# A change to a kernel

A Trainium2 kernel in Tile. Each change is traced through the code before it is run; then its result is given, and at the end why.

## The inputs

From the reference program:

~~~python
D_MODEL = 1024
BATCH = 1
SEQ = 1024
DEPTH = 2
N_A = DEPTH // 2
N_B = DEPTH - N_A
CHUNK = 64
LEFT_CHUNKS = 8
BAND = (LEFT_CHUNKS + 1) * CHUNK
PAD = LEFT_CHUNKS * CHUNK
D_RNN = D_MODEL
LRU_BLOCKS = 8
LRU_BW = D_RNN // LRU_BLOCKS
CONV_W = 4
LRU_C = 8.0
N_HEADS = 16
HEAD_DIM = D_MODEL // N_HEADS
MAX_REL = 2 * CHUNK
MIN_REL = -(CHUNK - 1)
NREL = MAX_REL - MIN_REL + 1
D_FF = 4 * D_MODEL
EPS = 1e-6
kernel_name = 'yoco_rglru_chunk_relbias_hybrid'
_drawn_inputs = setup_inputs
def setup_inputs(seed: int = 0) -> dict:
    key = jax.random.key(seed)
    ks = jax.random.split(key, 24)
    f32 = jnp.float32
    def nrm(k, shape, fan_in):
        return jax.random.normal(k, shape, f32) * (fan_in ** -0.5)
    def gain(k, shape):
        return 1.0 + 0.05 * jax.random.normal(k, shape, f32)
    x = jax.random.normal(ks[0], (BATCH, SEQ, D_MODEL), f32)
    a_norm = gain(ks[1], (N_A, D_MODEL))
    a_w_in = nrm(ks[2], (N_A, D_MODEL, 2 * D_RNN), D_MODEL)
    a_conv_w = nrm(ks[3], (N_A, CONV_W, D_RNN), CONV_W)
    a_conv_b = 0.01 * jax.random.normal(ks[4], (N_A, D_RNN), f32)
    a_w_gate = nrm(ks[5], (N_A, LRU_BLOCKS, LRU_BW, 2 * LRU_BW), LRU_BW)
    a_b_gate = 0.01 * jax.random.normal(ks[6], (N_A, LRU_BLOCKS, 2 * LRU_BW), f32)
    u = jax.random.uniform(ks[7], (N_A, D_RNN), f32, 0.9, 0.999)
    base = u ** (1.0 / LRU_C)
    a_lambda = jnp.log(base) - jnp.log1p(-base)
    a_w_out = nrm(ks[8], (N_A, D_RNN, D_MODEL), D_RNN)
    kv_norm = gain(ks[9], (D_MODEL,))
    w_kv = nrm(ks[10], (D_MODEL, 2 * N_HEADS * HEAD_DIM), D_MODEL)
    k_norm = gain(ks[11], (HEAD_DIM,))
    b_norm = gain(ks[12], (N_B, D_MODEL))
    b_w_q = nrm(ks[13], (N_B, D_MODEL, N_HEADS * HEAD_DIM), D_MODEL)
    b_q_norm = gain(ks[14], (N_B, HEAD_DIM))
    b_rel_bias = 0.1 * jax.random.normal(ks[15], (N_B, N_HEADS, NREL), f32)
    b_w_o = nrm(ks[16], (N_B, N_HEADS * HEAD_DIM, D_MODEL), N_HEADS * HEAD_DIM)
    mlp_norm = gain(ks[17], (DEPTH, D_MODEL))
    w_up = nrm(ks[18], (DEPTH, D_MODEL, D_FF), D_MODEL)
    w_down = nrm(ks[19], (DEPTH, D_FF, D_MODEL), D_FF)
    return {'x': x, 'a_norm': a_norm, 'a_w_in': a_w_in, 'a_conv_w': a_conv_w,
            'a_conv_b': a_conv_b, 'a_w_gate': a_w_gate, 'a_b_gate': a_b_gate,
            'a_lambda': a_lambda, 'a_w_out': a_w_out, 'kv_norm': kv_norm, 'w_kv': w_kv,
            'k_norm': k_norm, 'b_norm': b_norm, 'b_w_q': b_w_q, 'b_q_norm': b_q_norm,
            'b_rel_bias': b_rel_bias, 'b_w_o': b_w_o, 'mlp_norm': mlp_norm,
            'w_up': w_up, 'w_down': w_down}
def setup_inputs(seed=0):
    import zlib
    import numpy as np
    out = dict(_drawn_inputs(seed))
    spreads = {}
    factors = {'a_b_gate': 8.0,
     'kv_norm': 5.237,
     'k_norm': 8.0,
     'b_norm': 8.0,
     'b_q_norm': 8.0,
     'b_rel_bias': 8.0}
    for name, (base, spread) in spreads.items():
        noise = np.random.default_rng([zlib.crc32(name.encode()), seed]).standard_normal(out[name].shape)
        drawn = base * np.exp(spread * noise) if base else spread * noise
        out[name] = __import__('jax').numpy.asarray(drawn.astype(out[name].dtype))
    for name, factor in factors.items():
        out[name] = (out[name] * factor).astype(out[name].dtype)
    return out
~~~

## The kernel

This version passes the check below. Parts that the changes do not touch are left out, as marked.

~~~python
# ... lines 1 to 3 stand in the diff
from concourse import mybir
from concourse._compat import with_exitstack
from concourse.masks import make_identity
F32 = mybir.dt.float32
F32R = mybir.dt.float32r
AF = mybir.ActivationFunctionType
ALU = mybir.AluOpType
P = 128
T = 1024
D = 1024
NF = 8
H2 = 512
# ... lines 16 to 33 stand in the diff
    tc: tile.TileContext,
    xT: bass.AP,
    w_in: bass.AP,
    w_gate: bass.AP,
    w_out: bass.AP,
    w_kv: bass.AP,
    w_q: bass.AP,
    w_o: bass.AP,
    w_up: bass.AP,
    w_down: bass.AP,
    vecs: bass.AP,
    hnorm: bass.AP,
    relb: bass.AP,
    outT: bass.AP,
):
    nc = tc.nc
    act, dve, pool, pe = nc.scalar, nc.vector, nc.gpsimd, nc.tensor
    cp = ctx.enter_context(tc.tile_pool(name="cp", bufs=1))
    gp = ctx.enter_context(tc.tile_pool(name="gp", bufs=NG))
    sp = ctx.enter_context(tc.tile_pool(name="sp", bufs=NS))
    wp = ctx.enter_context(tc.tile_pool(name="wp", bufs=3))
    tp = ctx.enter_context(tc.tile_pool(name="tp", bufs=12))
    ps1 = ctx.enter_context(tc.tile_pool(name="ps1", bufs=1, space=bass.MemoryType.PSUM))
    dp = ctx.enter_context(tc.tile_pool(name="dp", bufs=1, space=bass.MemoryType.DRAM))
    cnt = [0]
    ring = [0]
    def nm(s):
        cnt[0] += 1
        return f"{s}_{cnt[0]}"
    def gf(s="g"):
        return gp.tile([P, H2], F32, tag="g", name=nm(s))
    def gr(s="r"):
        return gp.tile([P, H2], F32R, tag="g", name=nm(s))
    def sf(w=H2, s="s"):
        return sp.tile([P, w], F32, tag="s", name=nm(s))
    def tiny():
        return tp.tile([P, 1], F32, tag="t", name=nm("t"))
    def bank(tag=None):
        if tag is None:
            tag = ("pj", "tp", "sc", "pj", "tp", "sc", "po", "sc")[ring[0] % 8]
            ring[0] += 1
        return ps1.tile([P, H2], F32, tag=tag, name=nm(tag), bufs=BANKS[tag])
    def hs(h):
        return slice(h * H2, (h + 1) * H2)
    early = [PIN]
    def dma(dst, src):
        ins = nc.sync.dma_start(dst, src)
        if early[0]:
            early[0] -= 1
            tc.keep_in_program_order(ins)
    vec = cp.tile([P, NVEC, NF], F32, name="vec")
    hn = cp.tile([P, 2], F32, name="hn")
    ones = cp.tile([P, P], F32, name="ones")
    pool.memset(ones, 1.0)
    eps = cp.tile([P, 1], F32, name="eps")
    pool.memset(eps, EPS)
    bdiag = cp.tile([P, P], F32R, name="bdiag")
    pool.memset(bdiag.bitcast(F32), 0.0)
    pool.memset(bdiag.bitcast(F32)[0:64, 0:64], 1.0)
    pool.memset(bdiag.bitcast(F32)[64:128, 64:128], 1.0)
    ident = cp.tile([P, P], F32, name="ident")
    make_identity(nc, ident)
    g_kv, g_q = vec[:, V_KVN, :], vec[:, V_BN, :]
    wlist = [(w_in[NF], None, dve)]
    for n in range(1, NF):
        wlist.append((w_in[NF + n], None, dve if n < 3 else pool))
        if n >= LAG:
            wlist.append((w_in[n - LAG], None, pool))
    wlist += [(w_in[n], None, pool) for n in range(NF - LAG, NF)]
    wlist += [(w_out[j], None, dve) for j in range(NF)]
    def mlp_weights(layer):
        for c in range(NCHUNK):
            for m in range(4):
                wlist.append((w_up[layer, c * 4 + m], None, dve))
            for m in range(4):
# ... lines 109 to 128 stand in the diff
        act.activation(wh, raw, AF.Copy)
# ... lines 130 to 137 stand in the diff
        wh, wl = w
        n = len(xs)
        for k in range(n) if span is None else span:
            xh, xl = xs[k][half]
            pe.matmul(ps, lhsT=wh[:, k0 + k, :], rhs=xh, start=k == 0, stop=False)
            pe.matmul(ps, lhsT=wh[:, k0 + k, :], rhs=xl, start=False, stop=False)
            pe.matmul(ps, lhsT=wl[:, k0 + k, :], rhs=xh, start=False, stop=k == n - 1)
    def split(src, gain=None):
        h = gr("h")
        l = gr("l")
        if gain is None:
            act.activation(h, src, AF.Copy)
            dve.tensor_tensor(l, src, h.bitcast(F32), ALU.subtract)
        else:
            act.activation(h, src, AF.Copy, scale=gain)
            dve.scalar_tensor_tensor(l, src, gain, h.bitcast(F32), ALU.mult, ALU.subtract)
        return h, l
    def lnexp():
        tc.keep_in_program_order(act.preload_act_table_set("natural_log_exp_and_others"))
    def newton(r, ssum, n):
        t = sf()
        act.activation(t, r, AF.Square, scale=(0.5 / n) ** 0.5)
        dve.scalar_tensor_tensor(t, ssum, n * EPS, t, ALU.add, ALU.mult)
        dve.scalar_tensor_tensor(r, t, 1.5, r, ALU.subtract, ALU.mult)
    class Norm:
        def __init__(self):
            self.acc = [None, None]
        def add(self, half, x, eng=dve, sq=None):
            q = gf("acc") if self.acc[half] is None else sf()
            if sq is None:
                act.activation(q, x, AF.Square)
            else:
                sq.tensor_tensor(q, x, x, ALU.mult)
            if self.acc[half] is None:
                self.acc[half] = q
            else:
                eng.tensor_tensor(self.acc[half], self.acc[half], q, ALU.add)
        def rneg(self, half):
            s = bank()
            pe.matmul(s, lhsT=ones, rhs=self.acc[half], start=True, stop=True)
            r = gf("rneg")
            act.activation(r, s, AF.Ln, scale=1.0 / D, bias=eps)
            act.activation(r, r, AF.Exp, scale=-0.5)
            newton(r, s, D)
            return r
    lnexp()
    n1 = Norm()
    R = []
    X = [[None, None] for _ in range(NF)]
    xin = [[None, None] for _ in range(NF)]
    for h in range(2):
        for k in range(NF):
            xt = gf("x")
            dma(xt, xT[k, :, hs(h)])
            xin[k][h] = xt
# ... lines 193 to 203 stand in the diff
        n1.add(1, xin[k][1])
    R.append(n1.rneg(1))
    gq = cp.tile([P, 1], F32, name="gq")
    gk = cp.tile([P, 1], F32, name="gk")
    dve.tensor_scalar(gq, hn[:, 0:1], 0.125, None, ALU.mult)
    dve.tensor_scalar(gk, hn[:, 1:2], -1.0, None, ALU.mult)
    lam = vec[:, V_LAM, :]
    sps = cp.tile([P, NF], F32, name="sps")
    sp4 = cp.tile([P, NF], F32, name="sp4")
    sp8 = cp.tile([P, NF], F32, name="sp8")
    e0 = cp.tile([P, NF], F32, name="e0")
    e1 = cp.tile([P, NF], F32, name="e1")
    e2 = cp.tile([P, NF], F32, name="e2")
    dve.tensor_scalar(e0, lam, -1.0, None, ALU.mult)
    dve.tensor_tensor(e1, e0, lam, ALU.max)
    act.activation(e1, e1, AF.Exp, scale=-1.0)
    dve.tensor_scalar(e2, e1, 2.0, None, ALU.add)
    dve.reciprocal(e2, e2)
    dve.tensor_tensor(e1, e1, e2, ALU.mult)
    dve.tensor_tensor(e2, e1, e1, ALU.mult)
    dve.tensor_scalar(sps, e2, 1.0 / 19, 1.0 / 17, ALU.mult, ALU.add)
    for m in (15, 13, 11, 9, 7, 5, 3, 1):
        dve.tensor_tensor(sps, sps, e2, ALU.mult)
        dve.tensor_scalar(sps, sps, 1.0 / m, None, ALU.add)
    dve.scalar_tensor_tensor(sps, sps, 2.0, e1, ALU.mult, ALU.mult)
    dve.scalar_tensor_tensor(sps, e0, 0.0, sps, ALU.max, ALU.add)
    dve.tensor_scalar(sp4, sps, 4.0, None, ALU.mult)
    dve.tensor_scalar(sp8, sps, -8.0, None, ALU.mult)
    def rec_proj(n):
        w = next_w()
        rec = []
        for h in range(2):
            ps = bank()
            mm3(ps, w, 0, X, h)
            rt = sf(H2 + 3, "rec")
            if h == 0:
                dve.memset(rt[:, 0:3], 0.0)
            else:
                dve.tensor_copy(rt[:, 0:3], rec[0][:, H2 : H2 + 3])
            dve.scalar_tensor_tensor(rt[:, 3:], ps, -1.0, R[h], ALU.mult, ALU.mult)
            rec.append(rt)
        graw = wp.tile([P, 2, P], F32, tag="graw", name=nm("graw"), bufs=1)
        dma(graw, w_gate[:, n, :].rearrange("p (a b) -> p a b", a=2))
        gh = wp.tile([P, 2, P], F32R, tag="gh", name=nm("gh"), bufs=2)
        act.activation(gh, graw, AF.Copy)
        gl = wp.tile([P, 2, P], F32R, tag="gl", name=nm("gl"), bufs=2)
        pool.tensor_tensor(gl, graw, gh.bitcast(F32), ALU.subtract)
        return rec, (gh, gl)
    def conv(n, rec):
        c, cs = [], []
        for h in range(2):
            ct = gf("c")
            act.activation(
                ct, rec[h][:, 0:H2], AF.Identity,
                scale=vec[:, V_CW, n : n + 1], bias=vec[:, V_CB, n : n + 1],
            )
            for k in range(1, 4):
                dve.scalar_tensor_tensor(
                    ct, rec[h][:, k : k + H2], vec[:, V_CW + k, n : n + 1], ct, ALU.mult, ALU.add
                )
            c.append(ct)
            cs.append(split(ct))
        return c, cs
    def gates(n, gw, c, cs):
        r, i, t = [], [], []
        for e, dst, vb in ((0, r, V_BR), (1, i, V_BI)):
            for h in range(2):
                ps = bank()
                mm3(ps, gw, e, [cs], h)
                s = gf("sig")
                act.activation(s, ps, AF.Sigmoid, bias=vec[:, vb, n : n + 1])
                dst.append(s)
        for h in range(2):
            tt = gf("tanh")
            act.activation(tt, r[h], AF.Tanh, scale=sp4[:, n : n + 1])
            t.append(tt)
            pool.tensor_tensor(i[h], i[h], c[h], ALU.mult)
        for h in range(2):
            act.activation(r[h], r[h], AF.Exp, scale=sp8[:, n : n + 1])
        return r, i, t
    def lru(r, i, t):
        u, hh = [], []
        for h in range(2):
            q = gf("q")
            dve.tensor_scalar(r[h], r[h], 1.0, None, ALU.add)
            dve.scalar_tensor_tensor(q, t[h], 1.0, r[h], ALU.add, ALU.mult)
            dve.scalar_tensor_tensor(q, q, 4.0, r[h], ALU.subtract, ALU.mult)
            u.append(q)
        for h in range(2):
            act.activation(t[h], t[h], AF.Sqrt, scale=0.25)
        for h in range(2):
            dve.tensor_scalar(r[h], u[h], -0.5, -1.0, ALU.mult, ALU.add)
            dve.scalar_tensor_tensor(t[h], t[h], -1.0, u[h], ALU.mult, ALU.mult)
            pool.tensor_tensor(t[h], t[h], i[h], ALU.mult)
            ht = u[h]
            dve.tensor_tensor_scan(
                ht, r[h], t[h], 0.0 if h == 0 else hh[0][:, H2 - 1 : H2], ALU.mult, ALU.add
            )
            hh.append(ht)
        return hh
    def gelu_gate(n):
        w = next_w()
        for h in range(2):
            ps = bank()
            mm3(ps, w, 0, X, h)
            g = sf()
            dve.scalar_tensor_tensor(g, ps, -1.0, R[h], ALU.mult, ALU.mult)
            act.activation(g, g, AF.Gelu_apprx_tanh)
            dve.tensor_tensor(g, g, HS[n][h], ALU.mult)
            Y[n][h] = split(g)
    HS = [None] * NF
    Y = [[None, None] for _ in range(NF)]
    prev = None
    for n in range(NF + 1):
        if n < NF:
            rec, gw = rec_proj(n)
        if prev is not None:
            rit = gates(n - 1, *prev)
        if n < NF:
            prev = (gw, *conv(n, rec))
# ... lines 324 to 329 left out
    def out_order(j0):
        full = [(j, h) for j in range(j0, NF - 2) for h in range(2)]
        return full + [(j, h) for h in range(2) for j in range(NF - 2, NF)]
    class Out:
        def __init__(self, resid, mg):
            self.resid, self.mg = resid, mg
            self.norm = Norm()
            self.XR = [[None, None] for _ in range(NF)]
            self.XS = [[None, None] for _ in range(NF)]
            self.rr = [None, None]
        def first(self, ps, j, h):
            xo = sf()
            dma(xo, self.resid[j, :, hs(h)])
            xt = gf("xr")
            dve.tensor_tensor(xt, ps, xo, ALU.add)
            self.XR[j][h] = xt
        def last(self, j, h):
            xt = self.XR[j][h]
            self.norm.add(h, xt)
            g = None if self.mg is None else vec[:, V_MN + self.mg, j : j + 1]
            self.XS[j][h] = split(xt, g)
            if j == NF - 1:
                self.rr[h] = self.norm.rneg(h)
        def whole(self, Z, j0):
            ws = {}
            for j, h in out_order(j0):
                if j not in ws:
                    ws[j] = next_w()
                ps = bank()
                mm3(ps, ws[j], 0, Z, h)
                self.first(ps, j, h)
                self.last(j, h)
    def mlp(o, done):
        for c in range(NCHUNK):
            HID = [[None, None] for _ in range(4)]
            for mp in range(2):
                ws = [next_w() for m in range(2)]
                for h, m in ((0, 0), (0, 1), (1, 0), (1, 1)):
                    ps = bank()
                    mm3(ps, ws[m], 0, o.XS, h)
                    z = sf()
                    dve.scalar_tensor_tensor(z, ps, 0.0, o.rr[h], ALU.max, ALU.mult)
                    hh = gr("hid")
                    act.activation(hh, z, AF.Square)
                    pool.tensor_tensor(z, z, z, ALU.mult)
                    hl = gr("hid")
                    dve.tensor_tensor(hl, z, hh.bitcast(F32), ALU.subtract)
                    HID[2 * mp + m][h] = (hh, hl)
            last = c == NCHUNK - 1
            if last:
                order = [(j, h) for jp in range(2) for h in range(2) for j in (2 * jp, 2 * jp + 1)]
                order += [(j, h) for h in range(2) for j in range(4, 8)]
            else:
                order = [(j, h) for j in range(NF) for h in range(2)]
            ws = {}
            for j, h in order:
                if j // 2 not in ws:
                    ws[j // 2] = next_w()
                ps = bank()
                mm3(ps, ws[j // 2], (j % 2) * 4, HID, h)
                x = o.XR[j][h]
                dve.tensor_tensor(x, ps, x, ALU.add)
                if last:
                    done(j, h, x)
    lnexp()
    o1 = Out(xT, 0)
    o1.whole(Y, 0)
    x2d = dp.tile([NF, P, T], F32, name="x2d")
    od = dp.tile([NF, P, T], F32, name="od")
    o2 = Out(None, None)
    def done1(j, h, x):
        dma(x2d[j, :, hs(h)], x)
        o2.XR[j][h] = x
        o2.last(j, h)
    mlp(o1, done1)
# ... lines 405 to 410 stand in the diff
            self.Q = [[None, None], [None, None]]
# ... lines 412 to 506 stand in the diff
            sc = sf(640, "sc")
            mx = 3e38
            qc = slice((i % 4) * P, (i % 4 + 1) * P)
            for kh in range(2):
# ... lines 511 to 636 stand in the diff
            ps = bank()
            xh, xl = OS[NF - 1][h]
            pe.matmul(ps, lhsT=wl7[0][:, j, :], rhs=xh, start=True, stop=False)
            pe.matmul(ps, lhsT=wl7[0][:, j, :], rhs=xl, start=False, stop=False)
            pe.matmul(ps, lhsT=wl7[1][:, j, :], rhs=xh, start=False, stop=True)
            xt = o3.XR[j][h]
            dve.tensor_tensor(xt, ps, xt, ALU.add)
            o3.last(j, h)
    o3.whole(OS, JP)
    def done2(j, h, x):
        dma(outT[j, :, hs(h)], x)
    mlp(o3, done2)
_NAMES = [
    "xT", "w_in", "w_gate", "w_out", "w_kv", "w_q", "w_o", "w_up", "w_down", "vecs", "hnorm", "relb",
]
def _layout(inp):
    import numpy as np
    f = {k: np.asarray(v) for k, v in inp.items()}
    def blocks(w):
        nb = w.shape[1] // P
        return w.reshape(NF, P, nb, P).transpose(2, 1, 0, 3)
    a = {}
# ... lines 659 to 662 left out
    a["w_kv"] = blocks(f["w_kv"])
    a["w_q"] = blocks(f["b_w_q"][0])
# ... lines 665 to 672 left out
    rows = [f["a_norm"][0]] + [f["a_conv_w"][0][k] for k in range(4)] + [f["a_conv_b"][0]]
    rows += [f["a_b_gate"][0][:, :P].reshape(-1), f["a_b_gate"][0][:, P:].reshape(-1), f["a_lambda"][0]]
    rows += [f["kv_norm"], f["b_norm"][0], f["mlp_norm"][0], f["mlp_norm"][1]]
    a["vecs"] = np.stack([r.reshape(NF, P) for r in rows]).transpose(2, 0, 1)
# ... lines 677 to 680 left out
def kernel(**inputs):
    import numpy as np
    import concourse.bacc as bacc
    from concourse.bass_utils import run_bass_kernel_spmd
# ... lines 685 to 687 left out
    for name in _NAMES:
        a = lay[name]
        arrays[f"in_{name}"] = a
        args.append(
            nc.dram_tensor(f"in_{name}", a.shape, mybir.dt.from_np(a.dtype), kind="ExternalInput").ap()
        )
    args.append(nc.dram_tensor("out_0", (NF, P, T), F32, kind="ExternalOutput").ap())
# ... lines 695 to 699 left out
~~~

## The check

Each version is built for the chip and then run in the instruction-level simulator with its race detector on. The run must end, and the outputs must be finite and agree with the reference within bounds. A version can fail by a data race, a semaphore race, a deadlock, NaN or inf, wrong values, a read of memory that it has not written, or a refusal by the build. The simulator fills memory that was never written with NaN and refuses most reads of bytes that still belong to an earlier tile. Tile gives a tile its slot at its first write; tiles of one tag take their slots in the order in which the code first writes them, while other ready work may be reordered; a deadlock over slots is found when the kernel is built.

## Change 1, to the kernel above

~~~diff
--- before.py
+++ after.py
@@ -1,3 +1,4 @@
+import heapq
 from contextlib import ExitStack
 import concourse.bass as bass
 import concourse.tile as tile
@@ -16,18 +17,92 @@
 NH = 16
 HD = 64
 EPS = 1e-6
-NG = 70
-NS = 10
+NG = 67
+NS = 12
 BANKS = {"pj": 2, "tp": 2, "po": 1, "sc": 3}
 LAG = 3
-DEPTH = 2
 PIN = 22
-HEAD = 0
-JP = 4
+START = 38
+SLACK = 4
+ROWS = 2
+FR = 0.8
+LAT = 0.4
+C_DMA = 2.4
+JP = 2
+RAWS = 2
+AHEAD = 1
+ET = mybir.EngineType
+ENG = ()
 NCHUNK = 8
 MASK = 1e30
 V_AN, V_CW, V_CB, V_BR, V_BI, V_LAM, V_KVN, V_BN, V_MN = 0, 1, 5, 6, 7, 8, 9, 10, 11
 NVEC = 13
+def c_act(n):
+    return 0.05 + n * 0.0009
+def c_dve(n):
+    return 0.07 + n * 0.00105
+def c_pool(n):
+    return 0.02 + n * 0.0012
+class Plan:
+    def __init__(self):
+        self.now = self.t = 0.0
+        self.queue, self.count, self.busy = [], 0, {}
+    def use(self, engine, cost):
+        self.busy[engine] = max(self.busy.get(engine, 0.0), self.t) + cost
+        return self.busy[engine] + LAT
+    def pe(self, columns):
+        self.now = max(self.now, self.t) + columns / 2400
+        return self.now + LAT
+    def start(self, chain, t=None):
+        self.count += 1
+        heapq.heappush(self.queue, (max(self.t, self.now) if t is None else t, self.count, chain))
+    def flush(self):
+        while self.queue and self.queue[0][0] <= self.now:
+            self.t, _, chain = heapq.heappop(self.queue)
+            y = next(chain, None)
+            if isinstance(y, float):
+                self.start(chain, y)
+            elif y is not None:
+                y.wait(chain)
+    def idle(self):
+        if not self.queue:
+            return False
+        self.now = max(self.now, self.queue[0][0])
+        return True
+class Flag:
+    def __init__(self):
+        self.at, self.waiting = None, []
+    def is_set(self, t):
+        return self.at is not None and self.at <= t
+    def set(self, t):
+        self.at = t
+        for chain in self.waiting:
+            PLAN[0].start(chain, t)
+    def wait(self, chain):
+        if self.at is None:
+            self.waiting.append(chain)
+        else:
+            PLAN[0].start(chain, max(self.at, PLAN[0].t))
+class Sema:
+    def __init__(self, n):
+        self.times, self.waiting = [0.0] * n, []
+    def free(self, t):
+        return bool(self.times) and min(self.times) <= t
+    def take(self):
+        self.times.remove(min(self.times))
+    def release(self, t):
+        if self.waiting:
+            PLAN[0].start(self.waiting.pop(0), t)
+        else:
+            self.times.append(t)
+    def wait(self, chain):
+        if self.times:
+            t = min(self.times)
+            self.times.remove(t)
+            PLAN[0].start(chain, max(t, PLAN[0].t))
+        else:
+            self.waiting.append(chain)
+PLAN = [None]
 @with_exitstack
 def tile_yoco_rglru_chunk_attention(
     ctx: ExitStack,
@@ -109,20 +184,23 @@
                 wlist.append((w_down[layer, c * 4 + m], None, dve))
     mlp_weights(0)
     for t in range(NF):
-        wlist += [(w_q[t], g_q, pool), (w_kv[t], g_kv, pool), (w_kv[NF + t], g_kv, pool)]
+        wlist += [(w_kv[t], g_kv, pool), (w_q[t], g_q, pool), (w_kv[NF + t], g_kv, pool)]
     wlist += [(w_o[j], None, dve) for j in range(JP)]
     wlist.append((w_o[:, :, NF - 1, :].rearrange("j p m -> p j m"), None, dve))
     wlist += [(w_o[j], None, dve) for j in range(JP, NF)]
     mlp_weights(1)
-    ready = []
+    loading, ready = [], []
     fetched = [0]
     def fetch():
         if fetched[0] == len(wlist):
             return
         src, gain, eng = wlist[fetched[0]]
         fetched[0] += 1
-        raw = wp.tile([P, NF, P], F32, tag="raw", name=nm("raw"), bufs=2)
+        raw = wp.tile([P, NF, P], F32, tag="raw", name=nm("raw"), bufs=RAWS)
         dma(raw, src)
+        loading.append((raw, gain, eng))
+    def prep():
+        raw, gain, eng = loading.pop(0)
         if gain is not None:
             pool.tensor_tensor(raw, raw, gain.unsqueeze(2).broadcast_to([P, NF, P]), ALU.mult)
         wh = wp.tile([P, NF, P], F32R, tag="wh", name=nm("wh"))
@@ -130,8 +208,14 @@
         wl = wp.tile([P, NF, P], F32R, tag="wl", name=nm("wl"))
         eng.tensor_tensor(wl, raw, wh.bitcast(F32), ALU.subtract)
         ready.append((wh, wl))
-    def next_w():
-        while len(ready) < 2 and fetched[0] < len(wlist):
+    def next_w(late=False):
+        while len(ready) < (1 if late else 2) and fetched[0] + len(loading) > 0:
+            if not loading:
+                if fetched[0] == len(wlist):
+                    break
+                fetch()
+            prep()
+        while len(loading) < AHEAD and fetched[0] < len(wlist):
             fetch()
         return ready.pop(0)
     def mm3(ps, w, k0, xs, half, span=None):
@@ -193,11 +277,13 @@
             if h == 0 and k == 0:
                 dma(vec, vecs)
                 fetch()
+                prep()
             X[k][h] = split(xt, vec[:, V_AN, k : k + 1])
             if h == 0:
                 n1.add(h, xt, dve, pool)
             if h == 0 and k == NF - 1:
                 fetch()
+                prep()
                 dma(hn, hnorm)
     R.append(n1.rneg(0))
     for k in range(NF):
@@ -405,6 +491,13 @@
     X, R = o2.XS, o2.rr
     EV, OD = slice(0, 64), slice(64, 128)
     SIDES = ((EV, OD), (OD, EV))
+    SLE = pool
+    KEYS, QUERIES, VALUES = range(3)
+    plan = PLAN[0] = Plan()
+    tps = Sema(BANKS["tp"])
+    scs = Sema(BANKS["sc"])
+    pos = Sema(BANKS["po"])
+    rows = Sema(ROWS)
     class Proj:
         def __init__(self, t):
             self.t = t
@@ -412,95 +505,165 @@
             self.K = [[None, None], [None, None]]
             self.KL = [None, None]
             self.VS = [None, None]
-        def normed(self, q, sh, sl, gain):
+            self.made = {(kind, h): Flag() for kind in range(3) for h in range(2)}
+        def values(self, h, ps):
+            q = gf("q")
+            dve.scalar_tensor_tensor(q, ps, -1.0, R[h], ALU.mult, ALU.mult)
+            yield plan.use("dve", c_dve(H2))
+            yield tps
+            pt = bank("tp")
+            for b in range(4):
+                pe.transpose(pt[:, b * P : (b + 1) * P], q[:, b * P : (b + 1) * P], ident)
+            yield plan.pe(8 * P)
+            pv = pt.rearrange("p (b f) -> p b f", b=4)
+            vs = []
+            for e in range(2):
+                st = gr("vs").rearrange("p (b f) -> p b f", b=4)
+                hi, lo = st[:, :, e * 64 : e * 64 + 64], st[:, :, 64 - e * 64 : 128 - e * 64]
+                src = pv[:, :, e * 64 : e * 64 + 64]
+                act.activation(hi, src, AF.Copy)
+                yield plan.use("act", c_act(256))
+                dve.tensor_tensor(lo, src, hi.bitcast(F32), ALU.subtract)
+                last = plan.use("dve", c_dve(256))
+                vs.append(st)
+            tps.release(last)
+            self.VS[h] = vs
+            self.made[VALUES, h].set(last)
+        def normed(self, kind, h, ps):
+            keys = kind == KEYS
+            q = gf("q")
+            dve.scalar_tensor_tensor(q, ps, -1.0, R[h], ALU.mult, ALU.mult)
+            yield plan.use("dve", c_dve(H2))
+            sh = gr("sh")
+            act.activation(sh, q, AF.Square)
+            plan.use("act", c_act(H2))
+            s = sf()
+            pool.tensor_tensor(s, q, q, ALU.mult)
+            yield plan.use("pool", c_pool(2 * H2))
+            sl = gr("sl")
+            SLE.tensor_tensor(sl, s, sh.bitcast(F32), ALU.subtract)
+            yield plan.use("pool", c_pool(2 * H2)) if SLE is pool else plan.use("dve", c_dve(H2))
+            yield tps
             ss = bank("tp")
             pe.matmul(ss, lhsT=bdiag, rhs=sh, start=True, stop=False)
             pe.matmul(ss, lhsT=bdiag, rhs=sl, start=False, stop=True)
+            yield plan.pe(2 * H2)
             r = gf("hr")
             act.activation(r, ss, AF.Ln, scale=1.0 / HD, bias=eps)
+            yield plan.use("act", c_act(H2))
             act.activation(r, r, AF.Exp, scale=-0.5)
-            newton(r, ss, HD)
-            dve.scalar_tensor_tensor(q, q, gain, r, ALU.mult, ALU.mult)
-        def post(self, kind, h, q, sh, sl):
-            if kind == 2:
-                pt = bank("tp")
-                for b in range(4):
-                    pe.transpose(pt[:, b * P : (b + 1) * P], q[:, b * P : (b + 1) * P], ident)
-                pv = pt.rearrange("p (b f) -> p b f", b=4)
-                vs = []
-                for e in range(2):
-                    st = gr("vs").rearrange("p (b f) -> p b f", b=4)
-                    hi, lo = st[:, :, e * 64 : e * 64 + 64], st[:, :, 64 - e * 64 : 128 - e * 64]
-                    src = pv[:, :, e * 64 : e * 64 + 64]
-                    act.activation(hi, src, AF.Copy)
-                    dve.tensor_tensor(lo, src, hi.bitcast(F32), ALU.subtract)
-                    vs.append(st)
-                self.VS[h] = vs
-                return
-            self.normed(q, sh, sl, gk if kind else gq)
+            yield plan.use("act", c_act(H2))
+            x = sf()
+            act.activation(x, r, AF.Square, scale=(0.5 / HD) ** 0.5)
+            yield plan.use("act", c_act(H2))
+            dve.scalar_tensor_tensor(x, ss, HD * EPS, x, ALU.add, ALU.mult)
+            last = plan.use("dve", c_dve(H2))
+            tps.release(last)
+            yield last
+            dve.scalar_tensor_tensor(r, x, 1.5, r, ALU.subtract, ALU.mult)
+            yield plan.use("dve", c_dve(H2))
+            dve.scalar_tensor_tensor(q, q, gk if keys else gq, r, ALU.mult, ALU.mult)
+            yield plan.use("dve", c_dve(H2))
             even, odd, low = gr("ev"), gr("od"), gr("lo")
             act.activation(even, q, AF.Copy)
+            yield plan.use("act", c_act(H2))
             dve.tensor_tensor(low, q, even.bitcast(F32), ALU.subtract)
+            yield plan.use("dve", c_dve(H2))
             ev, od, lo = (x.bitcast(F32) for x in (even, odd, low))
             dma(od[OD], ev[OD])
-            dma(od[EV], ev[OD] if kind else lo[OD])
-            dma(ev[OD], ev[EV] if kind else lo[EV])
-            if kind:
+            dma(od[EV], ev[OD] if keys else lo[OD])
+            dma(ev[OD], ev[EV] if keys else lo[EV])
+            if keys:
                 self.KL[h] = low
             for e, st in enumerate((even, odd)):
-                (self.K if kind else self.Q)[e][h] = st
+                (self.K if keys else self.Q)[e][h] = st
+            self.made[kind, h].set(plan.t + C_DMA)
         def steps(self):
-            pending = None
-            for kind in range(3):
-                w = next_w()
+            for kind in (KEYS, QUERIES, VALUES):
+                w = yield from weight()
                 for h in range(2):
                     ps = bank("pj")
-                    for p in range(4):
-                        mm3(ps, w, 0, X, h, range(2 * p, 2 * p + 2))
-                        if p == 2 and pending is not None:
-                            self.post(*pending)
-                        if p < 3:
-                            yield
-                    q = gf("q")
-                    dve.scalar_tensor_tensor(q, ps, -1.0, R[h], ALU.mult, ALU.mult)
-                    sh = sl = None
-                    if kind < 2:
-                        sh = gr("sh")
-                        act.activation(sh, q, AF.Square)
-                        s = sf()
-                        pool.tensor_tensor(s, q, q, ALU.mult)
-                        sl = gr("sl")
-                        pool.tensor_tensor(sl, s, sh.bitcast(F32), ALU.subtract)
-                    pending = (kind, h, q, sh, sl)
-                    yield
-            self.post(*pending)
-            yield
-    def bias_tile(hd):
-        b = sf(640)
+                    for k in range(NF):
+                        mm3(ps, w, 0, X, h, (k,))
+                        plan.pe(3 * H2)
+                        if k == NF - 1:
+                            plan.start(self.values(h, ps) if kind == VALUES else self.normed(kind, h, ps))
+                        yield None
+    def prepare():
+        raw, gain, eng = loading.pop(0)
+        if gain is not None:
+            pool.tensor_tensor(raw, raw, gain.unsqueeze(2).broadcast_to([P, NF, P]), ALU.mult)
+            yield plan.use("pool", 1.9)
+        wh = wp.tile([P, NF, P], F32R, tag="wh", name=nm("wh"))
+        act.activation(wh, raw, AF.Copy)
+        yield plan.use("act", c_act(2 * H2))
+        wl = wp.tile([P, NF, P], F32R, tag="wl", name=nm("wl"))
+        eng.tensor_tensor(wl, raw, wh.bitcast(F32), ALU.subtract)
+        ready.append((wh, wl))
+        coming.pop(0).set(plan.use("pool", c_pool(4 * H2)) if eng is pool else plan.use("dve", c_dve(2 * H2)))
+        fetch()
+    coming = []
+    def weight():
+        if not ready:
+            yield coming[0]
+        w = ready.pop(0)
+        if loading:
+            coming.append(Flag())
+            plan.start(prepare())
+        return w
+    def load_bias(hd):
+        b = biases[hd] = sf(640)
         dma(b, relb[hd])
+        yield plan.t + C_DMA
         pool.tensor_scalar(b, b, -1.0, 1.0, ALU.mult, ALU.mult)
         pool.memset(b[0:64, 576:640], MASK)
         pool.memset(b[64:128, 0:64], MASK)
-        return b
-    class Fill:
-        def __init__(self, gen, total, slots):
-            self.gen, self.total, self.slots = gen, total, slots
-            self.at = self.done = 0
-        def __call__(self):
-            self.at += 1
-            want = self.total * self.at // self.slots
-            while self.done < want and next(self.gen, 0) != 0:
-                self.done += 1
-        def start(self, n):
-            while self.done < n and next(self.gen, 0) != 0:
-                self.done += 1
-        def drain(self):
-            for _ in self.gen:
-                pass
-    def scores(pr, e, h, u, bias, fill):
-        mine = SIDES[e][0]
-        probs = []
-        for i in (4 * h + 2 * u, 4 * h + 2 * u + 1):
+        biased[hd].set(plan.use("pool", 1.0))
+    class Unit:
+        def __init__(self, t, e, h, u):
+            self.t, self.e, self.h, self.u = t, e, h, u
+            self.i0 = i0 = 4 * h + 2 * u
+            full = list(range(max(0, i0 - 3), i0 + 1))
+            self.jobs = [[(kb, qi) for kb in full[g : g + 2] for qi in range(2)] for g in range(0, len(full), 2)]
+            self.jobs.append([(i0 + 1, 1)] + ([(i0 - 4, 0)] if i0 >= 4 else []))
+            self.probs = [None, None]
+            self.prev, self.weighed = None, Flag()
+            self.parts = [None] * len(self.jobs)
+            self.scored = [Flag(), Flag()]
+            self.spread = [Flag() for _ in self.jobs]
+        def run(self):
+            pr = projs[self.t]
+            yield pr.made[QUERIES, self.h]
+            yield pr.made[KEYS, self.h]
+            yield biased[2 * self.t + self.e]
+            for qi in range(2):
+                plan.start(self.score(qi))
+            yield self.scored[0]
+            yield self.scored[1]
+            for x in range(len(self.jobs)):
+                yield tps
+                plan.start(self.turned(x, self.transpose(x)))
+                yield plan.pe(2 * P * len(self.jobs[x]))
+            rows.release(plan.t)
+            if self.prev is not None:
+                yield self.prev.weighed
+            yield pr.made[VALUES, self.h]
+            if self.u == 0:
+                yield pos
+                room["po"] = bank("po")
+            po = room["po"]
+            for x in range(len(self.jobs)):
+                yield self.spread[x]
+                self.weigh(x, po)
+                yield plan.pe(4 * P * len(self.jobs[x]) // (1 if x == len(self.jobs) - 1 else 2))
+            self.weighed.set(plan.t)
+            if self.u == 1:
+                yield from self.leave(po)
+        def score(self, qi):
+            e, i = self.e, self.i0 + qi
+            pr, bias = projs[self.t], biases[2 * self.t + self.e]
+            mine = SIDES[e][0]
+            h = i // 4
             k0 = max(0, i - 4) * P
             k1 = (i + 1) * P
             wdt = k1 - k0
@@ -511,126 +674,164 @@
                 a, b = max(k0, kh * H2), min(k1, (kh + 1) * H2)
                 if a >= b:
                     continue
+                yield scs
                 ps = bank("sc")
                 kc = slice(a - kh * H2, b - kh * H2)
                 pe.matmul(ps[:, kc], lhsT=pr.Q[e][h][:, qc], rhs=pr.K[e][kh][:, kc], start=True, stop=False)
-                pe.matmul(ps[:, kc], lhsT=pr.Q[e][h][mine, qc], rhs=pr.KL[kh][mine, kc], start=False, stop=True)
+                pe.matmul(
+                    ps[:, kc], lhsT=pr.Q[e][h][mine, qc], rhs=pr.KL[kh][mine, kc], start=False, stop=True
+                )
+                yield plan.pe(2 * (b - a))
                 m = tiny()
                 dve.tensor_tensor_reduce(
                     sc[:, a - k0 : b - k0], ps[:, kc], bias[:, 640 - k1 + a : 640 - k1 + b],
                     scale=1.0, scalar=mx, op0=ALU.add, op1=ALU.min, accum_out=m,
                 )
+                last = plan.use("dve", c_dve(b - a))
+                scs.release(last)
                 mx = m
+            yield last
             sm = tiny()
             act.activation(sc[:, :wdt], sc[:, :wdt], AF.Exp, scale=-1.0, bias=mx, accum_out=sm)
+            yield plan.use("act", c_act(wdt) + 0.2)
             dve.reciprocal(sm, sm)
+            yield plan.use("dve", 0.08)
             pool.tensor_scalar(sc[:, :wdt], sc[:, :wdt], sm, 1.0, ALU.mult, ALU.mult)
-            probs.append((i, k0 // P, sc))
-            fill()
-        return probs
-    def spread(probs, u, fill):
-        i0 = probs[0][0]
-        full = list(range(max(0, i0 - 3), i0 + 1))
-        jobs = [[(kb, qi) for kb in full[g : g + 2] for qi in range(2)] for g in range(0, len(full), 2)]
-        edge = [(i0 + 1, 1)] + ([(i0 - 4, 0)] if i0 >= 4 else [])
-        jobs.append(edge)
-        parts = []
-        for job in jobs:
+            self.probs[qi] = (k0 // P, sc)
+            self.scored[qi].set(plan.use("pool", c_pool(wdt)))
+        def transpose(self, x):
             pt = bank("tp")
-            for g, (kb, qi) in enumerate(job):
-                i, kb0, sc = probs[qi]
+            for g, (kb, qi) in enumerate(self.jobs[x]):
+                kb0, sc = self.probs[qi]
                 pe.transpose(pt[:, g * P : (g + 1) * P], sc[:, (kb - kb0) * P : (kb - kb0 + 1) * P], ident)
+            return pt
+        def turned(self, x, pt):
+            job = self.jobs[x]
             n = len(job) * P
+            yield plan.t + n / 1200
             ph, pl = gr("ph"), gr("pl")
             act.activation(ph[:, :n], pt[:, :n], AF.Copy)
+            yield plan.use("act", c_act(n))
             dve.tensor_tensor(pl[:, :n], pt[:, :n], ph[:, :n].bitcast(F32), ALU.subtract)
-            if job is edge:
-                parts += [(kb, ph, pl, g * P, P, u * 256 + qi * P) for g, (kb, qi) in enumerate(job)]
+            last = plan.use("dve", c_dve(n))
+            tps.release(last)
+            c = self.u * 256
+            if x == len(self.jobs) - 1:
+                part = [(kb, ph, pl, g * P, P, c + qi * P) for g, (kb, qi) in enumerate(job)]
             else:
-                parts += [(job[g][0], ph, pl, g * P, 256, u * 256) for g in range(0, len(job), 2)]
-        fill()
-        return parts
-    def weigh(pr, e, po, parts):
-        for x, (kb, ph, pl, off, wid, col) in enumerate(parts):
-            st = pr.VS[kb // 4][e][:, kb % 4, :]
-            last = x == len(parts) - 1
-            pe.matmul(po[:, col : col + wid], lhsT=st, rhs=ph[:, off : off + wid], start=x == 0, stop=False)
-            pe.matmul(po[:, col : col + wid], lhsT=st, rhs=pl[:, off : off + wid], start=False, stop=last)
+                part = [(job[g][0], ph, pl, g * P, 256, c) for g in range(0, len(job), 2)]
+            self.parts[x] = part
+            self.spread[x].set(last)
+        def weigh(self, x, po):
+            vs = projs[self.t].VS
+            final = len(self.parts[x]) - 1 if x == len(self.jobs) - 1 else None
+            for y, (kb, ph, pl, off, wid, col) in enumerate(self.parts[x]):
+                st = vs[kb // 4][self.e][:, kb % 4, :]
+                out = po[:, col : col + wid]
+                pe.matmul(out, lhsT=st, rhs=ph[:, off : off + wid], start=x == 0 and y == 0, stop=False)
+                pe.matmul(out, lhsT=st, rhs=pl[:, off : off + wid], start=False, stop=y == final)
+        def leave(self, po):
+            t, e, h = self.t, self.e, self.h
+            mine, other = SIDES[e]
+            if e == 0:
+                room[h] = gf("o")
+            o = room[h]
+            tmp = sf()
+            act.activation(tmp[mine], po[other], AF.Copy)
+            yield plan.use("act", c_act(H2))
+            dve.tensor_tensor(o[mine], po[mine], tmp[mine], ALU.add)
+            last = plan.use("dve", c_dve(H2))
+            pos.release(last)
+            yield last
+            if e == 1:
+                if t < NF - 2:
+                    dma(od[t, :, hs(h)], o)
+                else:
+                    yield from self.halves(t, h, o)
+        def halves(self, k, h, o):
+            hi, lo = gr("h"), gr("l")
+            act.activation(hi, o, AF.Copy)
+            yield plan.use("act", c_act(H2))
+            dve.tensor_tensor(lo, o, hi.bitcast(F32), ALU.subtract)
+            OS[k][h] = (hi, lo)
+            split_o[k, h].set(plan.use("dve", c_dve(H2)))
+        def reload(self, k, h):
+            ot = sf()
+            dma(ot, od[k, :, hs(h)])
+            yield plan.t + C_DMA
+            yield from self.halves(k, h, ot)
     o3 = Out(x2d, 1)
     OS = [[None, None] for _ in range(NF)]
+    split_o = {(k, h): Flag() for k in range(NF) for h in range(2)}
+    projs = []
+    room = {}
+    biases = {}
+    biased = [Flag() for _ in range(NH)]
+    units = [Unit(t, e, h, u) for t in range(NF) for e in range(2) for h in range(2) for u in range(2)]
+    for a, b in zip(units, units[1:]):
+        b.prev = a
     def wo_steps():
-        for j in range(JP):
-            w = next_w()
-            for h in range(2):
+        ws = []
+        for _ in range(JP):
+            w = yield from weight()
+            ws.append(w)
+        for h in range(2):
+            for j, (wh, wl) in enumerate(ws):
                 ps = bank("pj")
-                for p in range(4):
-                    wh, wl = w
-                    for k in range(2 * p, min(2 * p + 2, NF - 1)):
-                        xh, xl = OS[k][h]
-                        pe.matmul(ps, lhsT=wh[:, k, :], rhs=xh, start=k == 0, stop=False)
-                        pe.matmul(ps, lhsT=wh[:, k, :], rhs=xl, start=False, stop=False)
-                        pe.matmul(ps, lhsT=wl[:, k, :], rhs=xh, start=False, stop=k == NF - 2)
-                    if p < 3:
-                        yield
-                o3.first(ps, j, h)
-                yield
-    def reload(k):
-        for h in range(2):
-            ot = sf()
-            dma(ot, od[k, :, hs(h)])
-            OS[k][h] = split(ot)
-    projs = [Proj(0)]
-    for _ in projs[0].steps():
-        pass
-    units = [(t, e, h, u) for t in range(NF) for e in range(2) for h in range(2) for u in range(2)]
-    biases = {0: bias_tile(0)}
-    def fresh(t):
-        if t < NF - 1:
-            projs.append(Proj(t + 1))
-            return Fill(projs[t + 1].steps(), 25, 22)
-        return Fill(wo_steps(), 8 * JP, 24)
-    fill = fresh(0)
-    ahead = []
-    def look(x):
-        if x >= len(units):
-            return
-        t, e, h, u = units[x]
-        if (h, u) == (0, 0) and 2 * t + e + 1 < NH:
-            biases[2 * t + e + 1] = bias_tile(2 * t + e + 1)
-        ahead.append(scores(projs[t], e, h, u, biases[2 * t + e], fill if x >= DEPTH else lambda: None))
-    fill.start(HEAD)
-    for x in range(DEPTH):
-        look(x)
-    o = po = None
-    for x, (t, e, h, u) in enumerate(units):
-        if (e, h, u) == (0, 0, 0):
-            o = [gf("o") for _ in range(2)]
-        if x + DEPTH < len(units) and x > 0:
-            if units[x + DEPTH][0] != units[x + DEPTH - 1][0]:
-                fill.drain()
-                if units[x + DEPTH][0] < NF - 1:
-                    fill = fresh(units[x + DEPTH][0])
-                else:
-                    for k in range(NF - 2):
-                        reload(k)
-        if (e, h, u) == (0, 0, 0) and t == NF - 1:
-            fill = fresh(t)
-        look(x + DEPTH)
-        parts = spread(ahead.pop(0), u, fill)
-        if u == 0:
-            po = bank("po")
-        weigh(projs[t], e, po, parts)
-        if u == 1:
-            mine, other = SIDES[e]
-            tmp = sf()
-            act.activation(tmp[mine], po[other], AF.Copy)
-            dve.tensor_tensor(o[h][mine], po[mine], tmp[mine], ALU.add)
-            if e == 1:
-                if t < NF - 2:
-                    dma(od[t, :, hs(h)], o[h])
-                else:
-                    OS[t][h] = split(o[h])
-    fill.drain()
+                for k in range(NF - 1):
+                    if (h, j) == (0, JP - 1) and k < NF - 2:
+                        plan.start(units[0].reload(k, 1))
+                    yield split_o[k, h]
+                    xh, xl = OS[k][h]
+                    pe.matmul(ps, lhsT=wh[:, k, :], rhs=xh, start=k == 0, stop=False)
+                    pe.matmul(ps, lhsT=wh[:, k, :], rhs=xl, start=False, stop=False)
+                    pe.matmul(ps, lhsT=wl[:, k, :], rhs=xh, start=False, stop=k == NF - 2)
+                    plan.pe(3 * H2)
+                    if k == NF - 2:
+                        o3.first(ps, j, h)
+                        plan.use("dve", c_dve(H2))
+                    yield None
+    def filling():
+        for t in range(NF):
+            projs.append(Proj(t))
+            n = 0
+            for y in projs[t].steps():
+                if y is None:
+                    n += 1
+                    if t == NF - 1 and 0 <= n - 5 * NF - 2 < NF - 2:
+                        plan.start(units[0].reload(n - 5 * NF - 2, 0))
+                yield y
+        yield from wo_steps()
+    fill = filling()
+    total = 8 * 6 * NF + 2 * JP * (NF - 1)
+    cost = [1.0 if n.h else FR for n in units]
+    due = [START]
+    for c in cost:
+        due.append(due[-1] + (total - START) * c / sum(cost))
+    filled = begun = 0
+    blocked = None
+    with tc.manual_schedule(engines=set(ENG)) if ENG else ExitStack():
+        plan.start(load_bias(0))
+        while True:
+            plan.flush()
+            if begun < len(units) and filled >= due[begun] and rows.free(plan.now):
+                n = units[begun]
+                begun += 1
+                rows.take()
+                if (n.h, n.u) == (0, 0) and 2 * n.t + n.e + 1 < NH:
+                    plan.start(load_bias(2 * n.t + n.e + 1))
+                plan.start(n.run())
+                continue
+            if fill is not None and (begun == len(units) or filled < due[begun] + SLACK):
+                if blocked is None or blocked.is_set(plan.now):
+                    blocked = next(fill, True)
+                    if blocked is None:
+                        filled += 1
+                    elif blocked is True:
+                        fill = blocked = None
+                    continue
+            if not plan.idle():
+                break
     wl7 = next_w()
     for j in range(JP):
         for h in range(2):
~~~

### Trace

**1. Hunks.**
- Imports and constants: `NG` 70→67 (tag `g`), `NS` 10→12 (tag `s`), `JP` 4→2, `START=38`, `ET = mybir.EngineType`. `Plan`, `Flag` and `Sema` are Python only and order the emission.
- `wlist`: K, Q, V per tile. `fetch` is split into `fetch` and `prep` (`raw` 2 slots, `wh`/`wl` 3).
- `next_w` keeps one `raw` load ahead; `prep()` follows each of the two early fetches.
- `Proj.values`, `normed`, `steps`, `prepare`, `weight`, `load_bias` and `Unit` are generators over banks `pj`, `tp`, `sc`, `po`.
- `wo_steps`, `reload` (reads DRAM `od`), `filling` and the driver loop replace `Fill` and `look`. No hand-written semaphore is added or removed.

**2. Space.** `g` loses 3×2048 = 6144 bytes per partition and `s` gains 2×2560 = 5120. The net is −1024, and PSUM stays at 8 banks.

**3. Do 67 `g` slots survive the recurrent phase?** Lines 324 to 329 are left out; the weight order puts gate `n-3` after projection `n`.
- At n=7: `X` 32, `R` 2, `Y[0..3]` 16, `HS[4..5]` 4, `r,i,t` 6, `conv(7)` 6, in all 66.
- In `lru`, `q` for h=0 is the 67th and `q` for h=1 the 68th.
- The h=0 chain (Sqrt, two DVE ops, `pool.tensor_tensor(t[h], t[h], i[h], ...)`) needs no new `g` tile and frees `i[0]`. That ready work may move ahead, so the second `q` gets a slot.
- At n=8: 32+2+20+4+6+2 = 66.

**4. `Out.whole`.** Before (5,0): `Z` 32, `acc` 2, five rows ×6 = 30, so 64. (5,0) brings 67, and `xr` of (5,1) must wait for a release.
- The matmuls of (5,1), (6,0), (7,0) need weights 5, 6, 7 (three `wh` slots) and three consecutive ring banks, but no `g` tile.
- (7,0) is the last reader of the h=0 half of `Z`, which releases 16 tiles.
- The same count reaches 71 at (6,0), above the old 70; this release is what resolves that count too.
- With `JP=2`, `o3.whole(OS, 2)` has the same totals.
- `mlp` holds 16+32+2+16 = 66, one under the limit.

**5. Weights.** After `mlp(o1)`, `ready` holds `w_kv[0]` and `loading` holds `w_q[0]`.
- `weight()` pops, then starts `prepare`, which ends in `fetch()`, so `loading` is refilled before the next pop.
- Sixteen steps of 0.64 separate pops, against about 3.7 for `prepare` to append.
- In `wo_steps` the second `weight()` finds `ready` empty and yields `coming[0]`, appended one call earlier.
- Live pairs are then `w_o[0]`, `w_o[1]` and the `wl7` block: three. `wl7 = next_w()` pops the right entry.
- Among the 22 pinned DMAs, number 21 is now the third `raw`. Its slot frees after the first `prep`, which depends only on DMA 3.

**6. Driver numbers.** `total` = 384+28 = 412, costs sum to 57.6, so `due[8t]` = 38+46.75t, with steps 5.19 (h=0) and 6.49 (h=1).
- Unit 8t begins at step 38−1.25t of `projs[t]`: 38 for t=0, 33 for t=4, 29.25 for t=7. The object exists, and the h=0 query chain starts at step 24.
- Unit 8t+2 begins at step 39.6 or later, past the h=1 queries at 32.
- Values start at steps 40 and 48. `rows.release(plan.t)` precedes `yield pr.made[VALUES, self.h]`, so `begun` advances. For t=7, `begun=58` allows filling to 380 (step 44) and `begun=59` to 387, past 384.
- The planner therefore does not lock on its own flags.

**7. Can the loop `break` early?** An empty queue while `blocked` is unset, or set for a future time, would do it.
- At `filled=384` the `values(1)` chain has just been queued and unit 58 is in flight.
- `split_o[k,1]` reloads start seven steps (4.5) before use, against 2.4 plus two short ops. `split_o[6,h]` comes from units 53 and 55.
- The queue is occupied at each blocking point.

**8. Names read before they are made?** Of the key and value flags, an h=1 unit waits only on `KEYS,1` and `VALUES,1`, yet reads `K[e][0]`, `KL[0]` and `VS[0]`. The h=0 chains run the same steps, start eight fill steps earlier, and `tps` serves waiters first in, first out. `biases[...]` is read in `score`, after `yield biased[...]`. `room[h]` is created in the e=0 `leave` and captured as `o`; the e=1 `leave` fills the other 64 partitions before `dma(od[...], o)`.

**9. `reload` against the writes of `od`.** `n - 5*NF - 2` gives k=0..5 at steps 42..47, `filled` 378..383, which needs `begun` ≥ 58. `od[5]` is written in units 45 and 47, eight or more units earlier in the `weighed` chain. The writes are emitted first, and `od` is a pool tile whose read-after-write Tile tracks.

**10. PSUM groups.** The Trainium skill, "PSUM — Partial Sum Buffer", states that a starting matmul clears the written bits of the whole bank on the quadrants it writes, so two groups open at once in one bank and quadrant cannot both use a starting matmul.
- u=1 starts in `po` only after `yield self.prev.weighed`, when all u=0 matmuls are emitted; that page says matmuls complete in program order.
- `start=x == 0 and y == 0` writes all 256 columns first (i0=0 gives one part of width 256), and the edge parts add inside them.
- Interleaved groups sit on separate tiles: `pj`, `sc`, `tp`.
- The `q` that evacuates `pj` is emitted at the next `flush`, before another fill step.
- `tps`, `scs` and `pos` are released after the last reader is emitted, and no chain holds two of them.
- GpSimd touches only SBUF operands. Each DVE op has at most one PSUM input.

**11. Slots during attention.**
- Near the end of tile t: `X`+`R` 34, seven tiles of `projs[t]`, ten of `projs[t+1]`, about four temporaries, up to 12 `ph`/`pl`, one `o`. That is near 68 at worst.
- Those `ph`/`pl` are freed by `weigh` matmuls whose `VS` tiles already exist, so a shortage delays and does not cycle.
- Where units wait for values, tile t−1 is mostly gone: about 34+10+10 plus the value tiles.
- At t=7 the 12 reloaded tiles arrive after step 40, when the 16 h=0 tiles of `X` are dead.
- Tag `s` holds four score rows, up to three biases and a few temporaries, inside 12.

**12. Arithmetic.** The inlined Newton step repeats `newton` term for term. `gk if keys else gq` and the `ev`/`lo` DMA choices match the new K-first weight order. `wo_steps` sums k=0..6, and `wl7` adds k=7.

**13. Weighing.** No fault is certain. The riskiest point is the cut to 67 `g` slots: the program-order peak passes it in `lru` and at (5,1) in `whole`. It is closed by `pool.tensor_tensor(t[h], t[h], i[h], ALU.mult)` and by the `out_order` tail, which free tiles without allocating any. A slot deadlock at build ranks first among the remaining risks, and a Python failure in the planner second. The forecast is a pass.

Verdict before the run: it passes the check (chance of passing: 77 in 100).

### Result

The version passed the check.

## Why change 1 passed

A near version deadlocked:

~~~text
DeadlockException: Deadlock detected!
Tile hid_551_2849 (needed by I-2850, InstActivation from kernel.py::459) is waiting for a slot of tag 'g' of pool 'gp' (bufs=62); all of that tag's slots are held by h_394_2001, h_400_2036, h_409_2078, h_415_2114, h_424_2156, h_430_2192, h_439_2234, h_445_2270, h_454_2312, h_460_2348, h_469_2390, h_475_2426, h_484_2468, h_493_2510, h_502_2555, h_508_2591, hid_521_2645, hid_522_2648, hid_525_2677, hid_526_2680, hid_529_2709, hid_530_2712, hid_533_2741, hid_534_2744, hid_543_2785, hid_544_2788, hid_547_2817, hid_548_2820, l_395_2002, l_401_2037, l_410_2079, l_416_2115, l_425_2157, l_431_2193, l_ [cut]
[cut]
~~~

From that version to this one:

~~~diff
--- before.py
+++ after.py
@@ -18,6 +18,6 @@
 HD = 64
 EPS = 1e-6
-NG = 62
-NS = 15
+NG = 67
+NS = 12
 BANKS = {"pj": 2, "tp": 2, "po": 1, "sc": 3}
 LAG = 3
@@ -25,7 +25,7 @@
 START = 38
 SLACK = 4
-ROWS = 4
+ROWS = 2
 FR = 0.8
-LAT = 0.15
+LAT = 0.4
 C_DMA = 2.4
 JP = 2
@@ -725,10 +725,10 @@
         def weigh(self, x, po):
             vs = projs[self.t].VS
-            final = x == len(self.jobs) - 1
+            final = len(self.parts[x]) - 1 if x == len(self.jobs) - 1 else None
             for y, (kb, ph, pl, off, wid, col) in enumerate(self.parts[x]):
                 st = vs[kb // 4][self.e][:, kb % 4, :]
                 out = po[:, col : col + wid]
                 pe.matmul(out, lhsT=st, rhs=ph[:, off : off + wid], start=x == 0 and y == 0, stop=False)
-                pe.matmul(out, lhsT=st, rhs=pl[:, off : off + wid], start=False, stop=final)
+                pe.matmul(out, lhsT=st, rhs=pl[:, off : off + wid], start=False, stop=y == final)
         def leave(self, po):
             t, e, h = self.t, self.e, self.h
~~~

The place that the message names is `mlp`, and `NG = 67` keeps it right. Of the other lines that differ, `NS` sizes tag `s`, and `ROWS`, `LAT` and the `stop` flag act only in the attention phase, which comes after `mlp(o1, done1)`. Through a chunk, tag `g` holds `o.XS` (32), `o.XR` (16) and `o.rr` (2), 50 tiles that later chunks read again. `HID` adds 4×2×2 = 16, so 66 slots are needed.

The near version had `NG = 62`, leaving 12. Its message lists 16 `h_` and 12 `hid_` holders, and `hid_551_2849` waits as the 13th, the `hh` of `HID[2][1]`. The list is cut; the other 34 are likely 16 `l_`, 16 `xr` and 2 `rneg`.

No `hid` can be released early. An h=0 tile is last read by the group (7,0), which needs the fourth `w_down` pair. `wh` and `wl` have 3 slots, and the first pair stays held by group (0,1), which reads the missing `HID[2][1]`. The message does not name this cycle; it is the likely one.

The rule comes from the code's count and the message: a tag needs as many slots as tiles that must be live together with no release among them. The earlier kernel had the same `mlp` lines, protected by `NG = 70`. The near version's deadlock was found at build, so no program existed. No run with `NG` from 63 to 66 is shown.

On a chip. No chip run of this version is shown, and a pass in the simulator leaves that open.

The trace in hindsight. Step 13 named the softer peaks as the closing lines: `lru` and (5,1) in `whole`. The near version's message lists all 16 `h_` tiles of an `Out`, so likely both phases scheduled with only 62 slots. The deciding count is the last line of step 4, "16+32+2+16 = 66", which is right but was given no weight. Step 3 rested on the left-out lines 324 to 329, and the attention totals of step 11 were estimates. The pass settles both doubts of step 13: no slot deadlock at build, and no failure in the planner.

To carry over. When a change lowers `bufs` of a shared tag, count the live tiles in every phase, unchanged ones included, and rank first the phase where no tile can be released before the last one is written.
